# A change to a kernel

A Trainium2 kernel in raw Bass. Each change is traced through the code before it is run; then its result is given, and at the end why.

## The inputs

From the reference program:

~~~python
D_MODEL = 1024
BATCH = 1
SEQ = 128
DEPTH = 2
DEC_BATCH = 1
DEC_SEQ = 512
PAST_LEN = 128
GRID_W = 64
Q_BLOCK = 128
HEAD_DIM = 64
ROPE_BASE = 10000.0
EPS = 1e-6
NEG_INF = -1e30
A_HEADS = 4
A_QK = 32
A_V = 64
B_HEADS = 4
B_KV = 2
WINDOW = 128
C_HEADS = 4
C_KV = 2
D_HEADS = 4
D_Q_LORA = 256
D_KV_LORA = 128
D_NOPE = 64
D_ROPE = 32
D_V = 64
D_QK = D_NOPE + D_ROPE
N_BRANCH = 4
BRANCH_W = 256
PEER_HEADS = 8
PEER_KEYS = 128
PEER_EXPERTS = PEER_KEYS * PEER_KEYS
PEER_QDIM = 256
PEER_HALF = PEER_QDIM // 2
PEER_TOPK = 16
PEER_CHUNK = 128
IN_SIZES = (A_HEADS * 2 * A_QK, A_HEADS * 2 * A_QK, A_HEADS * A_V,
            B_HEADS * HEAD_DIM, B_KV * HEAD_DIM, B_KV * HEAD_DIM,
            C_HEADS * HEAD_DIM, C_KV * HEAD_DIM, C_KV * HEAD_DIM,
            D_Q_LORA, D_KV_LORA, D_ROPE, N_BRANCH * D_MODEL)
IN_COLS = sum(IN_SIZES)
kernel_name = 'hybrid_diffusion_prefix_trunk_step'
~~~

The reference program's inputs, by name, type and shape:

~~~text
x_prompt: float32 [1, 128, 1024]
x_sample: float32 [1, 512, 1024]
c: float32 [1, 1024]
cache_a_k: float32 [1, 2, 128, 4, 2, 32]
cache_a_v: float32 [1, 2, 128, 4, 64]
cache_b_k: float32 [1, 2, 128, 2, 64]
cache_b_v: float32 [1, 2, 128, 2, 64]
cache_c_k: float32 [1, 2, 128, 2, 64]
cache_c_v: float32 [1, 2, 128, 2, 64]
cache_d_ckv: float32 [1, 2, 128, 128]
cache_d_krope: float32 [1, 2, 128, 32]
c_ctx: float32 [1024]
ada_w: float32 [2, 1024, 6144]
ada_b: float32 [2, 6144]
norm1_g: float32 [2, 1024]
norm2_g: float32 [2, 1024]
w_in: float32 [2, 1024, 6304]
a_lam: float32 [2, 4, 32]
a_qk_g: float32 [2, 2, 32]
a_subln_g: float32 [2, 64]
b_sink: float32 [2, 4]
b_qk_g: float32 [2, 2, 64]
c_qk_g: float32 [2, 2, 64]
d_qnorm_g: float32 [2, 256]
d_kvnorm_g: float32 [2, 128]
w_d_qb: float32 [2, 256, 384]
w_d_kvb: float32 [2, 128, 512]
d_qk_g: float32 [2, 2, 96]
w_branch: float32 [2, 4, 256, 1024]
w_out: float32 [2, 1024, 1024]
peer_wq: float32 [2, 1024, 2048]
peer_subkeys: float32 [2, 8, 2, 128, 128]
peer_u: float32 [2, 16384, 1024]
peer_v: float32 [2, 16384, 1024]
~~~

## The kernel

This version passes the check below. Parts that the changes do not touch are left out, as marked.

~~~python
import math
from contextlib import ExitStack
import numpy as np
import concourse.bass as bass
from concourse import mybir
F32 = mybir.dt.float32
F32R = mybir.dt.float32r
U32 = mybir.dt.uint32
ALU = mybir.AluOpType
ACT = mybir.ActivationFunctionType
AX = mybir.AxisListType
P = 128
D = 1024
DC = D // P
DEPTH = 2
LAT, CTX, PAST = 512, 128, 128
TOK = LAT + CTX
KEYS = LAT + PAST + CTX
# ... lines 19 to 25 left out
HEADS = 4
SCALE = {"A": A_QK ** -0.5, "B": HD ** -0.5, "C": HD ** -0.5, "D": D_QK ** -0.5}
# ... lines 28 to 30 left out
AHEAD, BESIDE = 12, 16
PER_TILE = AHEAD + BESIDE
BATCHES = 32
PICKS = PH * TOPK
# ... lines 35 to 41 stand in the diff
B_GATE = B_KV + 1
B_WOUT = B_GATE + N_GATE
B_WQ = B_WOUT + N_WOUT
# ... lines 45 to 56 stand in the diff
G_AQ, G_AK, G_BQ, G_BK, G_CQ, G_CK = range(128, 134)
G_QA, G_CKV, G_DQ, G_DK, G_SUB = 134, 136, 137, 138, 139
G_LAM, G_SINK, G_LINIT, G_LREST = 140, 268, 272, 273
G_FIRST = 274
G_ALL = 275
# ... lines 62 to 81 left out
PIECES = 8
assert AFTER >= 2 and PICKS == LTILES * BATCHES and BATCHES == 2 * BESIDE
def build(nc, xT, csT, consts, trig, vecs, ada, wfm, wv, wdq, wkv, wgate, wout, wq, subk, uT, urows, vtab,
# ... lines 85 to 102 left out
    with ExitStack() as ctx:
        def sb(name, shape, dt=F32):
            return ctx.enter_context(nc.sbuf_tensor(name, shape, dt))
        def sem(name):
            return ctx.enter_context(nc.semaphore(name))
# ... lines 108 to 111 left out
        CN = sb("CN", [P, C_ALL])
        GN = sb("GN", [P, G_ALL])
        MD = sb("MD", [P, 96])
        CS = sb("CS", [P, 16])
        SM = sb("SM", [P, 160])
        IDLE = sb("IDLE", [P, 128])
        NEXT = sb("NEXT", [P, 2 * N_ADA])
# ... lines 119 to 126 left out
        PS = ctx.enter_context(nc.psum_tensor("PS", [P, 8, 512], F32))
        PF = PS[:, :, :].rearrange("p a b -> p (a b)")
        def bank(b, n=512, parts=P):
            return PF[0:parts, 512 * b:512 * b + n]
# ... lines 131 to 134 left out
        ones, grp32, grp64 = (CN[:, c:c + P] for c in (C_ONES, C_G32, C_G64))
        rot32, rot64 = CN[:, C_RA:C_RA + P], CN[:, C_RB:C_RB + P]
        rot96 = CN[0:D_QK, C_RD:C_RD + D_QK]
        ident = CN[:, C_ID:C_ID + P]
# ... lines 139 to 143 left out
        MODT = PF[:, 1024:1024 + 2 * N_ADA]
        MD4 = MD[:, :].rearrange("p (w c g) -> p w c g", w=6, c=DC)
        SC = SM[:, 0:32].rearrange("p (n c g) -> p n c g", n=2, c=DC)
# ... lines 147 to 151 left out
        DK = a.take(HEADS, KEYS)
        QT = a.take(6, TOK)
        DQ = a.take(HEADS, TOK)
        QA = a.take(2, TOK)
# ... lines 156 to 161 stand in the diff
        SQX = HF[:, 6 * LAT:6 * LAT + TOK]
        YB, SQ, YN = q_.take(2, KEYS), q_.take(2, KEYS), q_.take(2, LAT)
        RST = q_.take(KEYS)
        STD = VD.rearrange("p a b -> p (a b)").rearrange("p (a b) -> p a b", a=2)
# ... lines 166 to 168 left out
        MODR = Arena(AR, AF - 512 * SETS, AF).take(SETS, 512)
# ... lines 170 to 178 left out
        NSQ, NSTD, NRS = n_.take(DC, TOK), n_.take(TOK), n_.take(TOK)
# ... lines 180 to 201 left out
        VRAW = HF[:, 0:4 * D].rearrange("p (a b) -> p a b", a=4)
        GT = WF[:, 0:4 * D].rearrange("p (s h e t) -> p s h e t", s=2, h=2 * LTILES, e=4)
        v_rows_at = [HF[:, 4 * D:5 * D], WF[:, 4 * D:5 * D], HX[:, 0:D], HX[:, D:2 * D]]
        YC = HX[:, 2 * D:3 * D]
# ... lines 206 to 219 left out
        bar, layer_free = sem("phase_ends"), sem("layer_free")
        c_in, l_in, x_in = sem("consts_in"), sem("layer_in"), sem("x_in")
        w_in = [sem(f"weights_in{k}") for k in range(RING)]
        w_used = sem("weights_used")
# ... lines 224 to 229 stand in the diff
        pj_ready, y_ready, qs_ready, qstd_ready = sem("proj_ready"), sem("raw_ready"), sem("head_sums"), sem("head_std")
        yn_ready, rot_ready, t1_ready, rope_done = sem("normed"), sem("rotated"), sem("cos_part"), sem("rope_done")
        v_out = sem("v_out")
        st_out = sem("states_out")
        s_ready, nm_ready, exp_done, p_ready = sem("scores"), sem("neg_max"), sem("exp_done"), sem("probs")
        t_ready, pt_ready, pv_done, o_done = sem("probs_turned"), sem("probs_t_out"), sem("pv_done"), sem("heads_out")
        sub_sq, sub_ss, sub_std, sub_done = sem("sub_squares"), sem("sub_sums"), sem("sub_std"), sem("sub_normed")
        g_ready, sg_ready, gm_free = sem("gate_ready"), sem("sigmoid_ready"), sem("gated")
        wo_done, q_done = sem("residual_added"), sem("peer_q_out")
        sc_ready, s_evac, cm_ready, ce_ready, tk_ready = (sem(n) for n in (
            "sub_scores", "sub_scores_out", "chosen_minus_max", "chosen_exp", "choice_ready"))
        tr_ready, ewt_ready, hot_ready, gmm_done, g_evac = (sem(n) for n in (
            "choice_turned", "choice_t_out", "one_hots", "gates_spread", "gates_copied"))
        gd_out = [sem(f"gates_stored{k}") for k in range(2)]
        ht_ready, hs_ready, hh_ready, hr_ready = sem("h_scaled"), sem("h_shifted"), sem("h_high"), sem("h_parts")
        hi_ready, split = sem("high_parts"), sem("blocks_split")
        ss_out, ss_in, ss_next = [sem(f"sub_scores_stored{k}") for k in range(2)], sem("sub_scores_in"), sem("next_sub_scores_in")
        uh_ready, u_split, vh_ready, v_split = (sem(n) for n in ("u_high", "u_split", "v_high", "v_split"))
        u_in, v_in = [sem(f"u_in{k}") for k in range(4)], [sem(f"v_in{k}") for k in range(4)]
        u_used, ge_done, u_split_pool = sem("u_used"), sem("gelu_done"), sem("u_split_by_pool")
        a_out = [sem(f"activations_stored{k}") for k in range(2)]
        x_turned, picked, dotted, ctx_gelu = (sem(n) for n in ("ctx_turned", "rows_chosen", "u_rows_dotted", "ctx_gelu"))
        ur_in, vr_in = [sem(f"u_rows_in{k}") for k in range(4)], [sem(f"v_rows_in{k}") for k in range(4)]
        a_in, g_in = [sem(f"activations_in{k}") for k in range(4)], [sem(f"gates_in{k}") for k in range(2)]
        hw_ready, hbh_ready, h_ready, v_used = (sem(n) for n in ("expert_gated", "expert_gated_high", "expert_gated_split", "v_used"))
        rows_added, sums_ready, sums_added, ctx_back = (sem(n) for n in (
            "v_rows_added", "expert_sums", "expert_sums_added", "ctx_turned_back"))
        y_out = sem("y_out")
        idle_cells = iter(range(128))
        def settled(eng):
# ... lines 260 to 265 left out
            elif eng.engine == nc.gpsimd.engine:
                nc.gpsimd.tensor_tensor(cell, eps, eps, ALU.mult)
            else:
                nc.tensor.matmul(bank(7)[:, 508:510], ident, iota[:, 0:2], start=True, stop=True)
        def phase_end(eng, l, n):
            eng.drain().then_inc(bar, 1)
# ... lines 272 to 275 left out
        def qcols(t):
            return slice(P * t, P * t + P)
        block = ctx.enter_context(nc.Block())
        @block.sync
        def _(sp):
            sp.dma_start(CN[:, :], consts).then_inc(c_in, 16)
            sp.dma_start(CS[:, :], csT).then_inc(c_in, 16)
            sp.dma_start(XT[:, :, :], xT).then_inc(x_in, 16)
            def load(l, n, dst, src):
                sp.wait_ge(w_used, block_no(l, n) + 1)
                sp.dma_start(dst, src).then_inc(w_in[n % RING], 16)
            for l in range(DEPTH):
# ... lines 288 to 300 stand in the diff
                sp.dma_start(KR[0:D_ROPE, LAT:NEWK], cache_kr[l]).then_inc(l_in, 16)
# ... lines 302 to 307 stand in the diff
                load(l, B_KV, WR[:, B_KV % RING, 0:HEADS * (D_QK + HD)], wkv[l])
                with sp.Fori(0, N_GATE // RING) as i:
                    for k in range(RING):
                        sp.wait_ge(w_used, i * RING + (block_no(l, B_GATE + k) + 1))
                        sp.dma_start(WR[:, k, 0:SLOT], wgate[l, i * RING + k]).then_inc(w_in[k], 16)
                for n in range(N_WOUT):
                    load(l, B_WOUT + n, WR[:, (B_WOUT + n) % RING, 0:D], wout[l, n])
                for n in range(N_WQ):
                    if n == RING:
                        sp.wait_ge(bar, l * (4 * NBAR) + 4 * 4)
                        sp.dma_start(SK[:, :, :], subk[l]).then_inc(l_in, 16)
                    load(l, B_WQ + n, WR[:, (B_WQ + n) % RING, 0:D], wq[l, n])
                    if l + 1 < DEPTH and n >= RING:
                        for step in (2 * (n - RING), 2 * (n - RING) + 1):
                            if step >= 3:
                                sp.wait_ge(next_used, STEPS * l + step - 2)
                            sp.dma_start(AHEAD_W[:, step % 3, :].rearrange("p (a t) -> p a t", a=2),
                                         ada[l + 1, 2 * step:2 * step + 2].rearrange("a b t -> b a t")).then_inc(next_in[step % 3], 16)
# ... lines 326 to 343 left out
                sp.wait_ge(w_used, block_no(l, BLOCKS) + RING)
# ... lines 345 to 367 left out
        def _(pe):
            for _ in range(RING):
                pe.nop().then_inc(w_used, 1)
            def both(out, lhsT, rhs, start, stop, n=TOK):
                pe.matmul(out(0, 512), lhsT, rhs(0, 512), start=start, stop=stop)
                return pe.matmul(out(512, n), lhsT, rhs(512, n), start=start, stop=stop)
            def cols(base, parts=P):
                return lambda lo, hi: PF[0:parts, base + lo:base + hi]
            def split_product(out, part, c, start, stop, whole, spans):
                for i, (w, h) in enumerate(((0, 0), (0, 1), (1, 0))):
                    for lo, hi in spans:
                        last = pe.matmul(out(lo, hi), part(w, c), whole(h, c, lo, hi), start=start and i == 0, stop=stop and i == 2)
# ... lines 380 to 384 left out
            def of_h(h, c, lo, hi):
                return HR[:, h, c, lo:hi]
            TWO = ((0, 512), (512, TOK))
            EVEN = ((0, TOK // 2), (TOK // 2, TOK))
            def half_cols(base):
                return lambda lo, hi: PF[:, base + (512 if lo else 0):base + (512 if lo else 0) + hi - lo]
            def weights(l, n):
                pe.wait_ge(w_in[n % RING], 16 * (loads(l, n) + 1))
                return WR[:, n % RING, :]
            def norm(l, which):
                for c in range(DC):
# ... lines 396 to 401 stand in the diff
                if c == DC - 1:
                    last.then_inc(ss_ready, 1)
            def project(l, n):
                kind, j = items[n]
# ... lines 406 to 408 left out
                if kind == "dq":
# ... lines 410 to 413 left out
                    for kc in range(2):
                        lhsT = w[:, kc * HEADS * D_QK + j * D_QK:kc * HEADS * D_QK + (j + 1) * D_QK]
                        last = both(cols(base, D_QK), lhsT, lambda lo, hi: QA[:, kc, lo:hi], kc == 0, kc == 1)
                    last.then_inc(w_used if j == HEADS - 1 else pj_ready, 1)
                elif kind == "dk":
                    w = weights(l, B_KV)
                    both(cols(base, D_QK), w[:, j * D_QK:(j + 1) * D_QK], lambda lo, hi: KT[:, 4, lo:hi], True, False, KEYS)
                    both(cols(base, D_QK), sel_kr, lambda lo, hi: KR[0:D_ROPE, lo:hi], False, True, KEYS).then_inc(pj_ready, 1)
                else:
                    part = halves(l, B_FM + n)
# ... lines 424 to 429 left out
            def head_sums(l, n):
# ... lines 431 to 437 left out
                group = {"aq": grp32, "ak": grp32, "bq": grp64, "bk": grp64, "cq": grp64, "ck": grp64,
                         "qa": ones, "ckv": ones}.get(kind, CN[0:D_QK, C_ONES:C_ONES + D_QK])
                if kind == "qa":
                    both(cols(2048), ones, lambda lo, hi: SQX[:, lo:hi], True, False)
                both(cols(2048, parts), group, lambda lo, hi: SQ[0:parts, n % 2, lo:hi], kind != "qa", True,
                     KEYS if kind == "dk" else TOK).then_inc(qs_ready, 1)
            def rotate(l, n):
# ... lines 445 to 449 left out
                if r >= 1:
                    pe.wait_ge(rope_done, l * NR + r)
                parts = D_QK if kind in ("dq", "dk") else P
                m = rot32 if kind[0] == "a" else rot96 if kind[0] == "d" else rot64
# ... lines 454 to 459 stand in the diff
                    for t in range(TILES):
                        for cc in range(2):
                            c = 2 * n + cc
                            for m, (h, x) in enumerate(((0, 0), (1, 0), (0, 1))):
                                last = pe.matmul(bank(t if t < 4 else 7), HR[:, h, c, qcols(t)], w[:, x, cc * 512:(cc + 1) * 512],
                                                 start=c == 0 and m == 0, stop=c == DC - 1 and m == 2)
                    last.then_inc(w_used, 1)
            def d_values(l):
                pe.wait_ge(y_ready, l * NI + NI)
                w = weights(l, B_KV)
                for t in range(KTILES):
                    last = pe.matmul(PF[:, 256 * t:256 * t + 256], KT[:, 4, qcols(t)], w[:, HEADS * D_QK:HEADS * (D_QK + HD)],
                                     start=True, stop=True)
                last.then_inc(w_used, 1)
            def scores(l, u):
                br, j, t, hh = units[u]
                h = 2 * j + hh
                for g in maps_of[u]:
                    if g >= 2:
                        pe.wait_ge(exp_done, l * NM + (g - 1))
                    if br == "A":
                        f = 2 * h + maps[g][1]
                        rows = slice(32 * (f % 4), 32 * (f % 4) + 32)
# ... lines 483 to 485 left out
                    else:
                        rows = slice(64 * (h // 2), 64 * (h // 2) + 64)
# ... lines 488 to 502 left out
            def weigh(l, u):
# ... lines 504 to 508 left out
                v = {"A": lambda kt: VT[:, kt, 64 * h:64 * h + 64],
                     "B": lambda kt: VT[:, kt, 256 + 64 * (h // 2):320 + 64 * (h // 2)],
                     "C": lambda kt: VT[:, kt, 384 + 64 * (h // 2):448 + 64 * (h // 2)],
                     "D": lambda kt: VD[:, kt, 64 * h:64 * h + 64]}[br]
                tiles = key_tiles(br, t)
                out = PF[64 * hh:64 * hh + 64, 3072 + 512 * (u // 2 % 2):3072 + 512 * (u // 2 % 2) + P]
                for i, kt in enumerate(tiles):
# ... lines 516 to 519 left out
            for l in range(DEPTH):
                def modulation(which, c):
                    n = 2 * (DC * which + c)
                    k = n % RING
                    pe.wait_ge(w_in[k], 16 * (loads(l, n) + 1))
                    for j in range(4):
                        last = pe.matmul(PF[32 * j:32 * j + 2, 2560 + 512 * which:3072 + 512 * which], CS[:, 2 * c:2 * c + 2],
                                         WR[:, k + j // 2, 512 * (j % 2):512 * (j % 2) + 512], start=c == 0, stop=c == DC - 1)
                        if j % 2:
                            last.then_inc(w_used, 1)
                def turn_modulation(which):
                    pe.wait_ge(ada_out, which + 1)
                    out = MODT.rearrange("p (s j q g) -> p s j q g", s=SETS, j=4, q=4)
                    pick = ident.rearrange("p (j r) -> p j r", j=4)[:, :, 0:2]
# ... lines 534 to 548 stand in the diff
                        if items[s] == ("dk", 0):
                            pe.wait_ge(l_in, l * 96 + 80)
                            pe.wait_ge(yn_ready, l * NN + (norm_no[at_item["ckv", 0]] + 1))
                        project(l, s)
# ... lines 553 to 566 left out
                for j in range(2):
                    pe.wait_ge(sub_sq, l * 2 + (j + 1))
                    both(cols(2048 + 1024 * j), grp64, lambda lo, hi: HSQ[:, j, lo:hi], True, True).then_inc(sub_ss, 1)
# ... lines 570 to 598 left out
                def next_modulation(step):
                    which, c = divmod(step, DC)
                    pe.wait_ge(next_in[step % 3], 16 * (STEPS // 3 * l + step // 3 + 1))
                    if which == 2 and c == 0:
                        pe.wait_ge(next_out, SETS * l + 1)
# ... lines 604 to 621 left out
                if l + 1 < DEPTH:
                    pe.wait_ge(next_out, SETS * (l + 1))
                    out = PF[:, 2048:2048 + 2 * N_ADA].rearrange("p (s j q g) -> p s j q g", s=SETS, j=4, q=4)
                    pick = ident.rearrange("p (j r) -> p j r", j=4)[:, :, 0:2]
# ... lines 626 to 698 left out
        def _(act):
            act.wait_ge(c_in, 32)
            nc.scalar.activation(SM[:, 144:160], CS[:, :], ACT.Sigmoid).then_inc(cs_sig, 1)
            act.wait_ge(x_in, 16)
            def norm(l, which):
                for c in range(DC):
                    if which == 1:
                        act.wait_ge(wo_done, l * N_WOUT + c + 1)
                    nc.scalar.activation(NSQ[:, c, :], XT[:, c, :], ACT.Square).then_inc(sq_ready, 1)
                if which == 1:
                    high(l, B_WQ)
                act.wait_ge(ss_ready, l * 2 + (which + 1))
                nc.scalar.activation(NSTD, PF[:, 2048 * which:2048 * which + TOK], ACT.Sqrt, bias=eps, scale=1.0 / D).then_inc(std_ready, 1)
            def high_h(l, which):
                for c in range(DC + 1):
# ... lines 714 to 719 left out
                    if c >= 1:
                        act.wait_ge(hs_ready, l * (2 * DC) + (which * DC + c))
                        nc.scalar.copy(HR[:, 0, c - 1, :], HT[:, c - 1, :]).then_inc(hh_ready, 1)
            def used(l, n):
                act.wait_ge(w_used, block_no(l, n) + RING + 1)
            def raw(l, n):
# ... lines 726 to 731 left out
                if kind == "kr":
                    nc.scalar.copy(KR[0:D_ROPE, 0:LAT], PF[0:D_ROPE, base:base + LAT])
                    nc.scalar.copy(KR[0:D_ROPE, NEWK:KEYS], PF[0:D_ROPE, base + LAT:base + TOK]).then_inc(y_ready, 1)
# ... lines 735 to 748 left out
                nc.scalar.activation(SQ[0:parts, n % 2, 0:w], PF[0:parts, base:base + w], ACT.Square).then_inc(y_ready, 1)
# ... lines 750 to 760 left out
            def exps(l, u):
# ... lines 762 to 764 left out
                for g in maps_of[u]:
                    s = slice(g % 8, g % 8 + 1)
                    act.wait_ge(nm_ready, l * NM + (g + 1))
                    if br == "B":
                        sink = GN[:, G_SINK + 2 * j + hh:G_SINK + 2 * j + hh + 1]
                        nc.scalar.activation(ES[:, s], sink, ACT.Exp, bias=NM_[:, s], scale=1.0)
                    n = P * len(key_tiles(br, t))
                    nc.scalar.activation(PB[:, u % 3, maps[g][1], 0:n], PF[:, 1024 * (g % 2):1024 * (g % 2) + n], ACT.Exp,
                                         bias=NM_[:, s], scale=SCALE[br], accum_out=SU[:, s]).then_inc(exp_done, 1)
            def turned(l, u):
# ... lines 775 to 779 left out
                nc.scalar.copy(PT[:, u % 2, 0:n], PF[:, 2048:2048 + n]).then_inc(pt_ready, 1)
            def modulation_rows(l, which):
                used(l, 2 * DC * (which + 1) - 1)
                if which == 0:
                    act.wait_ge(ada_clear, 1)
                for j in range(4):
# ... lines 786 to 791 stand in the diff
                nc.scalar.copy(OUT[:, 2 * "ABCD".index(br) + j, qcols(t)], bank(6 + g % 2, P)).then_inc(o_done, 1)
            def sigmoid(l, i, k):
                act.wait_ge(g_ready, l * N_GATE + i * 4 + (k + 1))
                act.wait_ge(gm_free, l * N_GATE + i * 4 + (k + 1))
                nc.scalar.activation(in_halves(SG[:, k % 2, :]), halved(1024 * (k % 2)), ACT.Sigmoid).then_inc(sg_ready, 1)
            def high(l, n):
                m = SPLIT_NO[n]
                act.wait_ge(w_in[n % RING], 16 * (loads(l, n) + 1))
                before = [x for x in SPLIT_NO if SPLIT_NO[x] == m - 2]
                if before:
                    used(l, before[0])
                nc.scalar.copy(UR[:, m % 2, 0, :], WR[:, n % RING, 0:D]).then_inc(hi_ready, 1)
            for l in range(DEPTH):
                norm(l, 0)
# ... lines 806 to 813 stand in the diff
                high_h(l, 0)
# ... lines 815 to 820 stand in the diff
                        used(l, B_V + N_V - 1)
                        for t in range(TILES):
                            nc.scalar.copy(VT[:, t if t < 4 else 5, :], bank(t if t < 4 else 7)).then_inc(v_out, 1)
                    if s < NI:
# ... lines 825 to 829 left out
                nc.scalar.copy(VD.rearrange("p a b -> p (a b)"), PF[:, 0:256 * KTILES])
# ... lines 831 to 833 left out
                act.dma_start(st_v[l], VT[:, 5, :]).then_inc(st_out, 16)
# ... lines 835 to 841 left out
                def high_gate(i, k):
# ... lines 843 to 846 left out
                    nc.scalar.copy(UR[:, m % 2, 0, :], WR[:, k % 4, 0:D]).then_inc(hi_ready, 1)
# ... lines 848 to 870 left out
                for n in range(N_WQ):
# ... lines 872 to 874 left out
                    if l + 1 < DEPTH and n in (8, 12, 15):
# ... lines 876 to 879 left out
                        for j in range(4):
                            rows = slice(32 * j, 32 * j + 2)
                            last = nc.scalar.copy(NEXTR[rows, which, :], bank(7 - which % 2)[rows, :])
                        last.then_inc(next_out, 1)
                    nc.scalar.copy(in_halves(PQ[:, n, :]), halved(1024 * (n % 3))).then_inc(q_done, 1)
                def high_u(n):
# ... lines 886 to 888 left out
                    nc.scalar.copy(u_part(n, 0), u_raw(n)).then_inc(uh_ready, 1)
                def gelu(n):
# ... lines 891 to 893 left out
                    nc.scalar.activation(AS[:, n % 2, :], bank(n % 2), ACT.Gelu).then_inc(ge_done, 1)
# ... lines 895 to 898 left out
                def store_gates(t, h, j):
                    act.wait_ge(g_evac, l * PICKS + BATCHES * t + BATCHES // 2 * (h + 1))
                    rows = slice(E1 // PIECES * j, E1 // PIECES * (j + 1))
                    act.dma_start(gates[2 * t + h, :, rows, :], GB[:, h, rows, :]).then_inc(gd_out[h], 16)
# ... lines 903 to 907 left out
                for i, t in enumerate(ORDER):
# ... lines 909 to 911 left out
                    nc.scalar.copy(SS[:, i % 2, :], PF[:, 0:2048]).then_inc(s_evac, 1)
# ... lines 913 to 925 left out
                for t in range(LTILES):
                    n0 = AHEAD + PER_TILE * t
                    for k in range(AHEAD):
                        if k == AHEAD - 1:
                            act.wait_ge(tr_ready, l * LTILES + t + 1)
                            nc.scalar.copy(EWT.rearrange("p a b -> p (a b)"), PF[:, 2048:2048 + 3 * P]).then_inc(ewt_ready, 1)
# ... lines 932 to 936 left out
                    for m in range(BATCHES):
# ... lines 938 to 942 left out
                        nc.scalar.copy(GB[:, h, :, at:at + 4], bank(2 + m % 2).rearrange("p (t e) -> p e t", t=4)).then_inc(g_evac, 1)
# ... lines 944 to 949 left out
                def high_v(m):
# ... lines 951 to 953 left out
                    nc.scalar.copy(VR[:, m % 4, 0, :], VRAW[:, m % 4, :]).then_inc(vh_ready, 1)
                def high_gated(m):
# ... lines 956 to 958 left out
                    nc.scalar.copy(HB[:, (m + 1) % 3, 0, :], HW[:, m % 4, :]).then_inc(hbh_ready, 1)
# ... lines 960 to 981 left out
        def _(dve):
# ... lines 983 to 987 left out
            nc.vector.tensor_tensor(CS[:, :], CS[:, :], SM[:, 144:160], ALU.mult).then_inc(cs_ready, 1)
            dve.wait_ge(x_in, 16)
            def norm(l, which):
                dve.wait_ge(std_ready, l * 2 + (which + 1))
                nc.vector.reciprocal(NRS, NSTD)
                dve.drain()
# ... lines 994 to 1004 left out
            def head_norm(l, n):
# ... lines 1006 to 1009 left out
                gcol = {"aq": G_AQ, "ak": G_AK, "bq": G_BQ, "bk": G_BK, "cq": G_CQ, "ck": G_CK, "qa": G_QA + 1,
# ... lines 1011 to 1015 left out
                dve.drain()
# ... lines 1017 to 1022 left out
                dve.drain().then_inc(yn_ready, 1)
            def rope(l, n):
# ... lines 1025 to 1032 left out
                dve.drain()
                dve.wait_ge(t1_ready, l * NR + (r + 1))
                nc.vector.tensor_tensor(target(kind, j)[:, 0:LAT], T1[0:parts, r % 2, :], T2[0:parts, :], ALU.add).then_inc(rope_done, 1)
                dve.drain()
            def maxima(l, u):
                br, j, t, hh = units[u]
                for g in maps_of[u]:
# ... lines 1040 to 1043 left out
                    if br == "B" and t < 4:
# ... lines 1045 to 1050 left out
                        dve.drain()
                    nc.vector.reduce_max(MX[:, s], PF[:, at:at + n], AX.X)
                    dve.drain()
                    if br == "B":
                        sink = GN[:, G_SINK + 2 * j + hh:G_SINK + 2 * j + hh + 1]
                        nc.vector.tensor_scalar(MX[:, s], MX[:, s], SCALE[br], sink, ALU.mult, ALU.max)
                        dve.drain()
                        nc.vector.tensor_scalar(NM_[:, s], MX[:, s], -1.0, None, ALU.mult).then_inc(nm_ready, 1)
                    else:
                        nc.vector.tensor_scalar(NM_[:, s], MX[:, s], -SCALE[br], None, ALU.mult).then_inc(nm_ready, 1)
            def normalise(l, u):
# ... lines 1062 to 1066 left out
                if br == "B":
                    nc.vector.tensor_tensor(SU[:, s], SU[:, s], ES[:, s], ALU.add)
                    dve.drain()
                nc.vector.reciprocal(RC[:, s], SU[:, s])
                dve.drain()
                p0, p1 = PB[:, u % 3, 0, 0:n], PB[:, u % 3, 1, 0:n]
                if br != "A":
                    nc.vector.tensor_scalar(p0, p0, RC[:, s], None, ALU.mult).then_inc(p_ready, 1)
# ... lines 1075 to 1078 left out
                dve.drain()
                nc.vector.scalar_tensor_tensor(p0, p1, r1, p0, ALU.mult, ALU.add).then_inc(p_ready, 1)
# ... lines 1081 to 1097 left out
            for l in range(DEPTH):
                dve.wait_ge(l_in, l * 96 + 16)
                lam = GN[:, G_LAM:G_LAM + 4 * A_QK].rearrange("p (i s k) -> p i s k", i=2, s=2)
                lamp = LAMP.rearrange("p (i k) -> p i k", i=2)
                nc.vector.tensor_tensor(lamp, lam[:, :, 0, :], lam[:, :, 1, :], ALU.mult)
                nc.vector.tensor_tensor(GSUB, GN[:, G_SUB:G_SUB + 1], GN[:, G_LREST:G_LREST + 1], ALU.mult)
                dve.drain()
                nc.vector.reduce_sum(LAMS, lamp, AX.X).then_inc(lam_sum, 1)
                dve.wait_ge(lam_exp, l + 1)
                nc.vector.tensor_tensor(NLAM, LAME[:, 1:2], LAME[:, 0:1], ALU.subtract)
# ... lines 1108 to 1127 stand in the diff
                        rope(l, s - 2)
                phase_end(dve, l, 1)
                for s in range(NU + 1):
                    if s < NU:
# ... lines 1132 to 1135 left out
                for j in range(2):
                    dve.wait_ge(sub_std, l * 2 + (j + 1))
                    nc.vector.reciprocal(HRS[:, j, :], HSTD[:, j, :])
                    dve.drain()
                    nc.vector.scalar_tensor_tensor(OUT[:, j, :], OUT[:, j, :], GSUB, HRS[:, j, :], ALU.mult, ALU.mult
                                                   ).then_inc(sub_done, 1)
                dve.wait_ge(st_out, l * 48 + 48)
                with dve.Fori(0, DC) as i:
                    for k in range(4):
                        dve.wait_ge(sg_ready, l * N_GATE + i * 4 + (k + 1))
                        dve.wait_ge(w_used, i * 4 + (block_no(l, B_GATE + k) + RING + 1))
                        br = PF[:, 2048 + 1024 * (k % 2):2048 + 1024 * (k % 2) + TOK]
                        if k == 0:
                            nc.vector.tensor_tensor(YS[:, i, :], SG[:, 0, :], br, ALU.mult).then_inc(gm_free, 1)
                        else:
                            nc.vector.tensor_tensor(GM[:, k % 2, :], SG[:, k % 2, :], br, ALU.mult)
                            dve.drain()
                            nc.vector.tensor_tensor(YS[:, i, :], YS[:, i, :], GM[:, k % 2, :], ALU.add).then_inc(gm_free, 1)
                for n in range(N_WOUT):
                    dve.wait_ge(w_used, block_no(l, B_WOUT + n) + RING + 1)
# ... lines 1156 to 1178 left out
                def choose(i, ew):
                    def sub_keys(b):
                        return V1[:, b, :], I1U[:, b, :], s1[:, b, :], s2[:, b, :]
                    def pairs(h):
# ... lines 1183 to 1189 left out
                    dve.drain()
                    indices8(sub_keys, range(SUB // 2))
                    indices8(sub_keys, range(SUB // 2, SUB))
                    dve.drain()
                    next8(sub_keys, range(SUB))
                    dve.drain()
                    next_indices8(sub_keys, range(SUB))
                    dve.drain()
# ... lines 1198 to 1200 left out
                    dve.drain()
                    first8(pairs, range(PH))
                    dve.drain()
                    indices8(pairs, range(PH))
                    dve.drain()
                    next8(pairs, range(PH))
                    dve.drain()
                    next_indices8(pairs, range(PH))
                    dve.drain()
# ... lines 1210 to 1212 left out
                    dve.drain()
                    nc.vector.tensor_copy(CAF, CAU)
                    nc.vector.tensor_copy(CBF, CBU)
                    dve.drain()
                    for side, place in enumerate((CAF, CBF)):
                        nc.vector.tensor_tensor(m1, place.unsqueeze(3).broadcast_to(all4),
                                                iota16.unsqueeze(1).unsqueeze(1).broadcast_to(all4), ALU.is_equal)
                        dve.drain()
                        nc.vector.tensor_tensor(m2, m1, F4[:, :, side, :].unsqueeze(2).broadcast_to(all4), ALU.mult)
                        dve.drain()
                        nc.vector.reduce_sum(ew[:, side, :].rearrange("p (h k) -> p h k", h=PH), m2, AX.X)
                        dve.drain()
                    dve.wait_ge(ce_ready, l * TILES + (i + 1))
                    nc.vector.reduce_sum(CSUM, CE, AX.X)
                    dve.drain()
                    nc.vector.reciprocal(CRC, CSUM)
                    dve.drain()
                    nc.vector.tensor_tensor(ew[:, 2, :].rearrange("p (h k) -> p h k", h=PH), CE,
                                            CRC.unsqueeze(2).broadcast_to([P, PH, TOPK]), ALU.mult)
                    dve.drain()
                def dot(k):
                    dve.wait_ge(ur_in[k % 4], 16 * (l * (PICKS // 4) + k // 4 + 1))
                    rows = u_rows_at[k % 4]
# ... lines 1236 to 1239 left out
                dve.drain()
                nc.vector.tensor_scalar(IDX.bitcast(U32), EWC[:, 0, :], GN[:, G_FIRST:G_FIRST + 1], None, ALU.add)
                dve.drain().then_inc(picked, 1)
# ... lines 1243 to 1266 left out
                dve.drain()
# ... lines 1268 to 1271 left out
                def gate(m):
# ... lines 1273 to 1276 left out
                    nc.vector.tensor_tensor(acts, acts, GT[:, m // 4 % 2, :, m % 4, :], ALU.mult).then_inc(hw_ready, 1)
# ... lines 1278 to 1281 left out
                def add_rows(k):
                    dve.wait_ge(vr_in[k % 4], 16 * (l * (PICKS // 4) + k // 4 + 1))
                    if k == 0:
                        dve.wait_ge(u_used, (l + 1) * E1)
                        nc.vector.tensor_scalar(YC, v_rows_at[0], CW[:, 0:1], None, ALU.mult).then_inc(rows_added, 1)
# ... lines 1287 to 1301 left out
                for i, d in enumerate(DS):
                    dve.wait_ge(sums_ready, l * DC + i + 1)
                    nc.vector.scalar_tensor_tensor(XT[:, d, 0:LAT], bank(d), MD4[:, 5, d, 0:1], XT[:, d, 0:LAT],
                                                   ALU.mult, ALU.add).then_inc(sums_added, 1)
                dve.wait_ge(ctx_back, l + 1)
                for c in range(DC):
                    nc.vector.scalar_tensor_tensor(XT[:, c, LAT:TOK], bank(DS[c // 4])[:, P * (c % 4):P * (c % 4) + P],
                                                   MD4[:, 5, c, 1:2], XT[:, c, LAT:TOK], ALU.mult, ALU.add)
                phase_end(dve, l, 5)
                dve.drain().then_inc(layer_free, 1)
        @block.gpsimd
        def _(pool):
# ... lines 1314 to 1316 left out
            def low_block(l, n):
                m = SPLIT_NO[n]
                pool.wait_ge(hi_ready, l * N_SPLIT + (m + 1))
                low(UR[:, m % 2, 1, :], WR[:, n % RING, 0:D], UR[:, m % 2, 0, :], split)
            for l in range(DEPTH):
                def low_h(which):
                    for c in range(DC):
                        pool.wait_ge(hh_ready, l * (2 * DC) + (which * DC + c + 1))
                        low(HR[:, 1, c, :], HT[:, c, :], HR[:, 0, c, :], hr_ready)
                if l == 0:
                    nc.gpsimd.memset(MODR, 0.0).then_inc(ada_clear, 1)
# ... lines 1328 to 1333 stand in the diff
                    r = rope_no[n]
                    parts = D_QK if kind in ("dq", "dk") else P
                    tab = {"a": 0, "b": 1, "c": 1, "d": 2}[kind[0]]
                    pool.wait_ge(yn_ready, l * NN + (norm_no[n] + 1))
# ... lines 1338 to 1341 left out
                    nc.gpsimd.tensor_tensor(T1[0:parts, r % 2, :], YN[0:parts, r % 2, :], TG[0:parts, 2 * tab, :],
                                            ALU.mult).then_inc(t1_ready, 1)
                for s in range(NI + 2):
                    if s < N_FM:
                        low_block(l, B_FM + s + 2)
# ... lines 1347 to 1436 left out
    for n, (size, start, rows) in enumerate(((A_QK, 0, P), (HD, 0, P), (D_ROPE, D_NOPE, D_QK))):
# ... lines 1438 to 1449 left out
def kernel(**inputs):
# ... lines 1451 to 1462 left out
    ada, wfm, wv, wdq, wkv, wgate, wout, wq, vecs, subk = ([] for _ in range(10))
# ... lines 1464 to 1534 left out
~~~

## The check

Each version is built for the chip and then run in the instruction-level simulator with its race detector on. The run must end, and the outputs must be finite and agree with the reference within bounds. A version can fail by a data race, a semaphore race, a deadlock, NaN or inf, wrong values, a read of memory that it has not written, or a refusal by the build. The simulator fills memory that was never written with NaN and refuses most reads of bytes that still belong to an earlier tile.

## Change 1, to the kernel above

~~~diff
--- before.py
+++ after.py
@@ -35,7 +35,8 @@
 RING = 4
 SLOT = 1280
 SETS, N_ADA, N_FM, N_V, N_GATE, N_WOUT, N_WQ = 3, 48, 14, 4, 32, 8, 16
-B_FM = N_ADA
+N_FIRST = N_ADA // SETS
+B_FM = N_FIRST
 B_V = B_FM + N_FM
 B_DQ = B_V + N_V
 B_KV = B_DQ + 1
@@ -45,12 +46,12 @@
 BLOCKS = B_WQ + N_WQ
 assert BLOCKS % RING == 0 and B_GATE % RING == 0
 def loads(l, n):
-    first = N_ADA if l else 0
-    pairs = 0 if l else sum(m % RING == n % RING for m in range(N_ADA) if m < n)
+    first = N_FIRST if l else 0
+    pairs = 0 if l else sum(m % RING == n % RING for m in range(N_FIRST) if m < n)
     before = loads(l - 1, BLOCKS + n % RING) if l else 0
     return before + (n - first) // RING - (pairs if n % 2 else 0)
 def block_no(l, n):
-    return l * (BLOCKS - N_ADA) + n
+    return l * (BLOCKS - N_FIRST) + n
 SPLIT_NO = {n: i for i, n in enumerate([*range(B_FM, B_DQ), *range(B_GATE, B_WOUT), *range(B_WQ, BLOCKS)])}
 N_SPLIT = len(SPLIT_NO)
 G_ADAB, G_N1, G_N2 = 0, 96, 112
@@ -156,6 +157,9 @@
         VT = a.take(KTILES, 512)
         VD = a.take(KTILES, 256)
         shared = a.at
+        DKF = DK.rearrange("p a b -> p (a b)")
+        REST_W = [VT[:, 0:4, :].rearrange("p a b -> p (a b)"), DKF[:, 0:2 * D]]
+        REST_R = [VT[:, 5, :], DKF[:, 2 * D:2 * D + 512]]
         q_ = Arena(AR, shared, AF)
         HF = HT[:, :, :].rearrange("p a b -> p (a b)")
         TG = HF[:, 0:6 * LAT].rearrange("p (a b) -> p a b", a=6)
@@ -224,6 +228,9 @@
         cs_ready, lam_sum, lam_exp = sem("cs_ready"), sem("lam_sum"), sem("lam_exp")
         ada_clear, ada_out, ada_turned = sem("modulation_cleared"), sem("modulation_out"), sem("modulation_turned")
         cs_sig = sem("cs_sig")
+        rest_in, rest_used = [sem(f"rest_of_modulation_in{k}") for k in range(2)], sem("rest_of_modulation_used")
+        rest_clear, rest_out, rest_turned, rest_kept = (sem(n) for n in (
+            "rest_rows_cleared", "rest_rows_out", "rest_turned", "rest_kept"))
         next_in, next_used = [sem(f"next_modulation_in{k}") for k in range(3)], sem("next_modulation_used")
         next_clear, next_out, next_turned = (sem(n) for n in ("next_rows_cleared", "next_rows_out", "next_turned"))
         sq_ready, ss_ready, std_ready = sem("norm_squares"), sem("norm_sums"), sem("norm_std")
@@ -288,13 +295,23 @@
                 sp.wait_ge(layer_free, l + 1)
                 sp.dma_start(GN[:, :], vecs[l]).then_inc(l_in, 16)
                 if l == 0:
-                    with sp.Fori(0, N_ADA // RING) as i:
+                    with sp.Fori(0, N_FIRST // RING) as i:
                         for k in (0, 2):
                             sp.wait_ge(w_used, i * RING + (k + 2))
                             sp.dma_start(WR[:, k:k + 2, 0:D], ada[l, bass.ds(i * RING + k, 2)].rearrange("a b t -> b a t")
                                          ).then_inc(w_in[k], 16)
+                def load_rest(step):
+                    if step >= 2:
+                        sp.wait_ge(rest_used, step - 1)
+                    sp.dma_start(REST_W[step % 2].rearrange("p (a t) -> p a t", a=2),
+                                 ada[l, N_FIRST + 2 * step:N_FIRST + 2 * step + 2].rearrange("a b t -> b a t")
+                                 ).then_inc(rest_in[step % 2], 16)
                 for n in range(RING):
                     load(l, B_FM + n, WR[:, (B_FM + n) % RING, 0:D], wfm[l, n])
+                if l == 0:
+                    sp.wait_ge(ss_ready, 1)
+                    for step in range(4):
+                        load_rest(step)
                 sp.wait_ge(hr_ready, l * (2 * DC) + DC)
                 sp.dma_start(TG[:, :, :], trig).then_inc(l_in, 16)
                 sp.dma_start(KT[:, :, LAT:NEWK], cache_k[l]).then_inc(l_in, 16)
@@ -302,6 +319,9 @@
                 sp.dma_start(VT[:, 4, :], cache_v[l]).then_inc(l_in, 16)
                 for n in range(RING, N_FM):
                     load(l, B_FM + n, WR[:, (B_FM + n) % RING, 0:D], wfm[l, n])
+                    if l == 0 and 2 * n - 3 < 2 * DC:
+                        for step in (2 * n - 4, 2 * n - 3):
+                            load_rest(step)
                 for n in range(N_V):
                     load(l, B_V + n, WR[:, (B_V + n) % RING, 0:D], wv[l, n])
                 load(l, B_DQ, WR[:, B_DQ % RING, 0:2 * HEADS * D_QK], wdq[l])
@@ -396,6 +416,11 @@
                     pe.wait_ge(sq_ready, l * (2 * DC) + (which * DC + c + 1))
                     last = both(cols(0), ones, lambda lo, hi: NSQ[:, c, lo:hi], c == 0, c == DC - 1)
                 last.then_inc(ss_ready, 1)
+            def norm_sum(c):
+                pe.wait_ge(sq_ready, c + 1)
+                last = both(cols(0), ones, lambda lo, hi: NSQ[:, c, lo:hi], c == 0, c == DC - 1)
+                if c == DC - 1:
+                    last.then_inc(ss_ready, 1)
             def square_sums(l, c):
                 pe.wait_ge(sq_ready, l * (2 * DC) + (DC + c + 1))
                 last = both(cols(2048), ones, lambda lo, hi: NSQ[:, c, lo:hi], c == 0, c == DC - 1)
@@ -454,6 +479,7 @@
                 pe.matmul(bank(6, LAT, parts), m, YN[0:parts, r % 2, :], start=True, stop=True).then_inc(rot_ready, 1)
             def values(l):
                 pe.wait_ge(y_ready, l * NI + N_FM)
+                pe.wait_ge(rest_kept, 1)
                 for n in range(N_V):
                     pe.wait_ge(split, l * N_SPLIT + (SPLIT_NO[B_V + n] + 1))
                     w = UR[:, SPLIT_NO[B_V + n] % 2]
@@ -534,15 +560,37 @@
                     for q in range(4):
                         last = pe.matmul(out[:, which, :, q, :], MODR[:, which, P * q:P * q + P], pick, start=True, stop=True)
                     last.then_inc(ada_turned, 1)
-                norm(l, 0)
+                def rest_step(step):
+                    which, c = divmod(step, DC)
+                    pe.wait_ge(rest_in[step % 2], 16 * (step // 2 + 1))
+                    if step == DC:
+                        pe.wait_ge(rest_out, 1)
+                    for j in range(4):
+                        last = pe.matmul(bank(7)[32 * j:32 * j + 2, :], CS[:, 2 * c:2 * c + 2],
+                                         REST_W[step % 2][:, 512 * j:512 * j + 512], start=c == 0, stop=c == DC - 1)
+                    last.then_inc(rest_used, 1)
+                def turn_rest():
+                    pe.wait_ge(rest_out, 2)
+                    out = PF[:, 3584:3648].rearrange("p (s j q g) -> p s j q g", s=2, j=4, q=4)
+                    pick = ident.rearrange("p (j r) -> p j r", j=4)[:, :, 0:2]
+                    for which in range(2):
+                        for q in range(4):
+                            last = pe.matmul(out[:, which, :, q, :], REST_R[which][:, P * q:P * q + P], pick, start=True, stop=True)
+                    last.then_inc(rest_turned, 1)
                 if l == 0:
-                    for which in range(SETS):
-                        for c in range(DC):
-                            modulation(which, c)
-                    for which in range(SETS):
-                        turn_modulation(which)
+                    for c in range(DC):
+                        norm_sum(c)
+                        modulation(0, c)
+                    turn_modulation(0)
+                else:
+                    norm(l, 0)
                 phase_end(pe, l, 0)
                 for s in range(NI + 2):
+                    if l == 0 and s < DC:
+                        rest_step(2 * s)
+                        rest_step(2 * s + 1)
+                    if l == 0 and s == 9:
+                        turn_rest()
                     if s == N_FM:
                         values(l)
                     if s < NI:
@@ -786,6 +834,14 @@
                     rows = slice(32 * j, 32 * j + 2)
                     last = nc.scalar.copy(MODR[rows, which, :], PF[rows, 2560 + 512 * which:3072 + 512 * which])
                 last.then_inc(ada_out, 1)
+            def rest_rows(which):
+                act.wait_ge(rest_used, DC * (which + 1))
+                if which == 0:
+                    act.wait_ge(rest_clear, 1)
+                for j in range(4):
+                    rows = slice(32 * j, 32 * j + 2)
+                    last = nc.scalar.copy(REST_R[which][rows, :], bank(7)[rows, :])
+                last.then_inc(rest_out, 1)
             def heads(l, g):
                 br, j, t, _ = units[2 * g]
                 act.wait_ge(pv_done, l * NU + (2 * g + 2))
@@ -806,8 +862,7 @@
                 act.wait_ge(lam_sum, l + 1)
                 nc.scalar.activation(LAME, LAMS, ACT.Exp).then_inc(lam_exp, 1)
                 if l == 0:
-                    for which in range(SETS):
-                        modulation_rows(l, which)
+                    modulation_rows(l, 0)
                 high(l, B_FM)
                 high(l, B_FM + 1)
                 phase_end(act, l, 0)
@@ -815,6 +870,8 @@
                 for s in range(NI + 1):
                     if s < N_FM:
                         high(l, B_FM + s + 2)
+                    if l == 0 and s in (4, 8):
+                        rest_rows(s // 4 - 1)
                     if s == N_FM:
                         for n in range(2, N_V):
                             high(l, B_V + n)
@@ -1108,20 +1165,31 @@
                 dve.drain()
                 nc.vector.tensor_tensor(NLAM, NLAM, GN[:, G_LINIT:G_LINIT + 1], ALU.subtract)
                 if l == 0:
-                    dve.wait_ge(ada_turned, SETS)
-                    nc.vector.tensor_copy(NEXT[:, :], MODT)
-                    dve.drain()
-                nc.vector.tensor_tensor(MD[:, :], NEXT[:, :], GN[:, G_ADAB:G_ADAB + 2 * N_ADA], ALU.add)
+                    norm(l, 0)
+                    dve.wait_ge(ada_turned, 1)
+                    nc.vector.tensor_copy(NEXT[:, 0:32], MODT[:, 0:32])
+                    dve.drain()
+                made = 32 if l == 0 else 2 * N_ADA
+                nc.vector.tensor_tensor(MD[:, 0:made], NEXT[:, 0:made], GN[:, G_ADAB:G_ADAB + made], ALU.add)
                 dve.drain()
-                for which, gcol in enumerate((G_N1, G_N2)):
+                for which, gcol in ((0, G_N1), (1, G_N2))[0:1 if l == 0 else 2]:
                     gain = GN[:, gcol:gcol + 16].rearrange("p (c g) -> p c g", c=DC)
                     nc.vector.scalar_tensor_tensor(SC[:, which], MD4[:, 3 * which + 1], 1.0, gain, ALU.add, ALU.mult)
                 dve.drain()
-                norm(l, 0)
+                if l > 0:
+                    norm(l, 0)
                 phase_end(dve, l, 0)
                 scaled(l, 0)
                 dve.wait_ge(l_in, l * 96 + 80)
                 for s in range(1, NI + 2):
+                    if l == 0 and s == 10:
+                        dve.wait_ge(rest_turned, 1)
+                        nc.vector.tensor_copy(NEXT[:, 32:96], PF[:, 3584:3648]).then_inc(rest_kept, 1)
+                        dve.drain()
+                        nc.vector.tensor_tensor(MD[:, 32:96], NEXT[:, 32:96], GN[:, G_ADAB + 32:G_ADAB + 96], ALU.add)
+                        dve.drain()
+                        nc.vector.scalar_tensor_tensor(SC[:, 1], MD4[:, 4], 1.0, GN[:, G_N2:G_N2 + 16].rearrange("p (c g) -> p c g", c=DC),
+                                                       ALU.add, ALU.mult)
                     if s <= NI:
                         head_norm(l, s - 1)
                     if s >= 2:
@@ -1328,6 +1396,9 @@
                 low_block(l, B_FM)
                 low_block(l, B_FM + 1)
                 phase_end(pool, l, 0)
+                if l == 0:
+                    nc.gpsimd.memset(REST_R[0], 0.0)
+                    nc.gpsimd.memset(REST_R[1], 0.0).then_inc(rest_clear, 1)
                 low_h(0)
                 def cos_part(n):
                     kind, _ = items[n]
~~~

### Trace

1. The hunks in order.
 - Constants: N_FIRST = 16, B_FM = 16; `loads` and `block_no` use N_FIRST.
 - New views: REST_W[0] = VT[:,0:4,:] (2048 columns), REST_W[1] = DKF[:,0:2048], REST_R[0] = VT[:,5,:], REST_R[1] = DKF[:,2048:2560].
 - New semaphores rest_in[2], rest_used, rest_clear, rest_out, rest_turned, rest_kept.
 - SP: 4 Fori trips instead of 12; `load_rest` for steps 0 to 15.
 - PE: `norm_sum`; `rest_step` and `turn_rest` on bank 7; `values` waits on rest_kept.
 - ACT: `rest_rows`. DVE: norm moved ahead of the first third, late copy of 64 columns. Pool: two memsets of REST_R.

2. Ring counts. B_FM = 16, B_V = 30, B_DQ = 34, B_KV = 35, B_GATE = 36, B_WOUT = 68, B_WQ = 76, BLOCKS = 92. 92 % 4 = 0 and 36 % 4 = 0, so the assert holds. Every start moved by 32, so n % RING is unchanged. For l = 0, n = 16: first = 0, pairs = 4, loads = 16//4 = 4; w_in[0] had 4 pair loads, one per trip, so the next wait is 5·16. For n = 17, loads = (17//4) − 4 = 0, which is right because the pairs raise only w_in[0] and w_in[2]. For l = 1: loads(0, 92 + n % 4) + (n − 16)//4 − (pairs = 0) follows. block_no(1, n) = 76 + n, and layer 0 ends at 92 = 76 + 16. The counts agree.

3. First third on PE. `modulation(0, c)` uses n = 2c, waits on w_in[k] and raises w_used twice, 16 in all. SP's Fori waits i·4 + k + 2 on w_used, which began at RING = 4: i = 0, k = 2 needs 4; i = 3, k = 2 needs 16, which is 12 uses. Block pair 14, 15 overwrites slots 2, 3 last used by blocks 10, 11, the 12 uses. It holds. ACT `used(l, 15)` waits 15 + 5 = 20 = 4 + 16.

4. Does interleaving norm_sum and modulation damage either PSUM sum? norm_sum writes columns 0 to 639, banks 0 and 1; modulation(0) writes 2560 to 3071, bank 5. They are separate banks, so one's start flag clears none of the other's bits. turn_modulation writes at 1024, bank 2; ACT reads bank 5 after used(15), by which time every writer there is done. Does PE need cs_ready before CS? The lines before `norm` in the PE part are left out; the earlier modulation read the same CS under the same waits at that place or in lines 534 to 548 before the first use. The printed diff removes no such wait.

5. DVE order: norm(0, 0) runs before ada_turned. It needs std_ready, from ACT after ss_ready, from PE after eight norm sums. PE interleaves modulation between the sums; modulation needs weights from SP, which need w_used. SP first waits on layer_free, shown before, and makes no wait on DVE. ACT norm precedes lam_exp, and DVE waits lam_exp before norm; lam_sum is raised before. There is no cycle. `scaled` follows phase_end and uses SC. SC[:,0] is written before phase_end. MD columns 0 to 31 hold w = 0, 1, since 6 × 8 × 2 = 96 columns; MD4[:, 1] is columns 16 to 31, which are made. MD4[:, 4] is columns 64 to 79, made by the late copy.

6. Does SP reach load_rest without waiting on itself? The load of B_FM+3 = 19 needs w_used ≥ 20, given by the 16 first uses; then ss_ready ≥ 1, then steps 0 and 1 with no wait, steps 2 and 3 wait rest_used 1 and 2. Those need PE in s = 0, after PE's phase_end 0. SP has not yet sent `TG`, caches or frames of `hr_ready`. PE at phase_end 0 waits, presumably, for the five or four engines' drains. ACT reaches its end after high(B_FM) and high(B_FM+1), whose blocks are loaded; DVE reaches its own; Pool likewise after low_block 0 and 1. Is SP among the bar counters? bar waits elsewhere are `4 * 4` and NBAR groups of 4, so PE, ACT, DVE, Pool. SP is absent. PE then runs rest_step(0), rest_step(1) before project(0), needing only loads 0 and 1. SP's waits for steps 2 and 3 pass.

7. Later steps. For n = 4, SP does load(20), waiting w_used ≥ 21, that is 17 − hence project(0)'s use; then steps 4 and 5, waiting rest_used 3 and 4. PE at s = 1 does steps 2, 3, already loaded, before project(1). At s = 2 it needs steps 4, 5, behind load(20), behind project(0)'s use of block 16. project(0) ran at s = 0. If blocks of split kinds are freed at project, s = n − 4 gives the use. n = 9: 2n − 3 = 15 < 16, so steps 14, 15 follow load(25), which needs block 21's use at s = 5; PE wants steps 14, 15 at s = 7. It also needs rest_used 13 and 14, given at s = 6. No cycle. n = 10 gives 17, out. Sixteen steps are covered: 0 to 3 and 4 to 15.

8. Does project(0) need something behind SP's wait? DVE waits l_in 80 after `scaled`; SP sends TG after hr_ready ≥ 8, after its steps 2, 3. hr_ready comes from low_h, needing HT from scaled, independent of SP. PE's steps 2, 3 come at s = 1 but steps 0, 1 at s = 0 suffice. Closed.

9. rest_rows and bank 7. Step 7 ends which 0 at s = 3; step 8 (s = 4) waits rest_out 1. ACT gives it at its s = 4, after high(B_FM+6) and the raw calls of its s < 4. high(22) needs block 22, n = 6, load after block 18 used at PE s = 2, and after steps 6, 7 (n = 5), rest_used 6 at s = 2. It also needs `used` for split m − 2, block 20, project(4)! SPLIT m = 6 waits used(block with m = 4) = block 20. Block 20 is used by project at s = 4, but PE's rest_step(8) at s = 4 comes before project(4).

10. That suspicion, followed. high(l, B_FM+s+2) at ACT s = 4 has n = 22, m = 6, before = block 20 (m = 4). `used(0, 20)` waits w_used ≥ 25, meaning 21 uses, counting 16 + blocks 16 to 20. PE issues block 20's use in project(4), provided project(n) consumes block B_FM+n, as `halves(l, B_FM + n)` states. PE at s = 4 runs rest_step(8) first: `if step == DC: pe.wait_ge(rest_out, 1)`. rest_out comes only from ACT `rest_rows(0)`, which stands after `high(l, B_FM + s + 2)` at s = 4. ACT queue is in order, so ACT waits for w_used 25 and PE waits for rest_out 1.

11. Check that items[s] for s < 14 are all FM blocks and that ACT's s = 4 is the meaning of `s in (4, 8)`: s // 4 − 1 = 0 and 1, so yes. Could w_used reach 25 otherwise? Starts at 4; uses before project(4) are 16 modulation plus blocks 16, 17, 18, 19 = 24. The only other raiser is `last.then_inc(w_used...)` in dq, values, d_values and later phases. Is project(4) possibly only one use late? The left-out lines 424 to 429 hold the increment; the wait in `values` on y_ready and the dq form support one per project, in order. Is high at s = 4 perhaps index 6 with m − 2 = 4? SPLIT_NO enumerates range(16, 34) from 0, so 22 is 6 and 6 − 2 = 4, block 20.

12. The UR buffer has two halves, m % 2, so the wait on block 20 is a genuine reuse guard for half 0. The earlier code had no PE wait on ACT at that point beyond y-type evacuation, so this pairing is new. At s = 8 the same form is harmless: rest_out 2 is first awaited at PE s = 9, after project(8).

13. Remaining places. REST_R memset by Pool follows phase_end, raising rest_clear before the row copies. `values` waits rest_kept before bank 7 is rewritten. VT[:,4] from cache_v is outside REST_W[0] and REST_R[0]. DK's first write comes at a late item, and DKF has 4 × 768 = 3072 columns against 2560.

14. Forecast: at layer 0, s = 4, PE sits at rest_out ≥ 1 and ACT at w_used ≥ 25, each holding the other's increment. This occurs on every schedule, before any later data fault can be met, so a hang is expected. The remaining doubt is the left-out lines of project's increment.

Verdict before the run: it deadlocks (chance of passing: 10 in 100).

### Result

The version deadlocked.

~~~text
DeadlockException: Deadlock detected!
simulate(): machine quiescent with 40 timeline(s) still parked — deadlock:
  core 0 I-123: parked on SemWait { wait: SyncWait { sync_type: semaphore, id: 119, ant_name: Some("rest_of_modulation_used"), wait_mode: sem_ge_imm, wait_value: Some(9), wait_reg: None }, receive_overhead_ns: 0 }
  core 0 I-24791: parked on SemWait { wait: SyncWait { sync_type: semaphore, id: 109, ant_name: Some("weights_used"), wait_mode: sem_ge_imm, wait_value: Some(25), wait_reg: None }, receive_overhead_ns: 8 }
  core 0 I-2706: parked on SemWait { wait: SyncWait { sync_type: semaphore, id: 121, ant_name: Some("rest_rows_out"), wait_mode: sem_ge_imm, wait_value: Some(1), wait_reg: None }, receive_overhead_ns: 29 }
[cut]
~~~

## Trying a fix

Step 10 found it. `weights_used` ≥ 25 is ACT's `used(0, 20)` inside `high` at s = 4; `rest_rows_out` ≥ 1 is PE's `rest_step(8)`, ahead of `project(4)`. `rest_of_modulation_used` ≥ 9 is SP's step 10, stuck behind them. The list is cut. `rest_rows` must precede that `high`.

~~~diff
--- before.py
+++ after.py
@@ -869,8 +869,8 @@
                 high_h(l, 0)
                 for s in range(NI + 1):
+                    if l == 0 and s in (4, 8):
+                        rest_rows(s // 4 - 1)
                     if s < N_FM:
                         high(l, B_FM + s + 2)
-                    if l == 0 and s in (4, 8):
-                        rest_rows(s // 4 - 1)
                     if s == N_FM:
                         for n in range(2, N_V):
~~~

At ACT s = 4, rest_rows(0) needs rest_used 8, which PE raises at s = 3 before project(3). rest_out then frees rest_step(8) and project(4), whose use brings w_used to 25. At s = 8, rest_used 16 likewise comes from PE s = 7. No count changes. The main risk is a hidden overlap: REST_W[1] is loaded after ss_ready alone, while NSTD and NRS are still live, and their left-out arena start may lie over DK. Chance of passing: 68 in 100.

The patched version passed the check.

The run confirms that the swap breaks the cycle and shows no race over the hidden arena starts; the patched version was not run on a chip. The patch cures the fault, but the `high` calls at s = 4 and 8 now follow the row copies; s = 8 had no cycle, and its half was not tested alone. "ss_ready alone" is inexact: SP's `load` of block 19 waits on `w_used` before `load_rest(1)`.

## Why change 1 failed

The rule is in the code: each queue meets its waits in program order, and the Trainium skill's page on PSUM calls ScalarE's queue strict FIFO. Its TensorE page lets only LDWEIGHTS move ahead, while MATMULs stay in order. Before the change the modulation was finished ahead of this loop, so no row copy stood between a `high` and the project it waits for. A chip would likely hang too (not run).

The trace in hindsight. Steps 9 to 11 decided it, and they hold.

Step 5 is false where SP "makes no wait on DVE": SP has `sp.wait_ge(layer_free, l + 1)`, and the printed increment is DVE's, `dve.drain().then_inc(layer_free, 1)` at a layer's end; the one that lets layer 0 start is left out. Its finding of no cycle there survives, as SP went on to step 10 of the rest loads.

Step 4 is false where it offers lines 534 to 548 as a place for PE's wait on `cs_ready` and calls the lines before the `norm` call left out: the diff prints lines 534 to 548, the lines before them in the layer loop are printed too, and none holds such a wait. If PE makes that wait, it stands in left-out lines; the run of the patched version showed no race on `CS`.

Step 6 guessed the phase_end members ("presumably"). Steps 9, 11, 12 and 13 lean on left-out lines for raw, project's increment, earlier PE waits and DK's first write. The failing run settles step 14's doubt about the increment as far as the count of 24; the data checks of step 13 were first tried in full by the run of the patched version, which passed.

To carry over. When a change adds a cross-engine wait inside an existing software pipeline, list what each of the two queues must finish before reaching its increment, above all buffer-reuse waits that run ahead by several trips, and check that the two increments do not each stand behind a wait for the other.
